# A change to a kernel

A Trainium2 kernel in raw Bass. Each change is traced through the code before it is run; then its result is given, and at the end why.

## The inputs

From the reference program:

~~~python
D_MODEL = 1024
BATCH = 1
SEQ = 256
DEPTH = 1
ATTN_HEAD_DIM = 64
ATTN_HEADS = D_MODEL // ATTN_HEAD_DIM
ATTN_KV_HEADS = ATTN_HEADS // 4
ATTN_GROUP = ATTN_HEADS // ATTN_KV_HEADS
WINDOW = 128
MLSTM_HEADS = 8
MLSTM_V_DIM = D_MODEL // MLSTM_HEADS
MLSTM_QK_DIM = MLSTM_V_DIM // 2
MLSTM_CHUNK = 64
CONV_WIDTH = 4
GATE_SOFTCAP = 15.0
D_FF = ((8 * D_MODEL // 3 + 127) // 128) * 128
FFN_RESIDUAL_WEIGHT = 0.5
NORM_EPS = 1e-6
SZ_AQ = ATTN_HEADS * ATTN_HEAD_DIM
SZ_AK = ATTN_KV_HEADS * ATTN_HEAD_DIM
SZ_AV = ATTN_KV_HEADS * ATTN_HEAD_DIM
SZ_MQ = MLSTM_HEADS * MLSTM_QK_DIM
SZ_MK = MLSTM_HEADS * MLSTM_QK_DIM
SZ_MV = MLSTM_HEADS * MLSTM_V_DIM
SZ_MO = MLSTM_HEADS * MLSTM_V_DIM
SZ_MI = MLSTM_HEADS
SZ_MF = MLSTM_HEADS
SZ_GATES = 2 * D_MODEL
F_OFFSET = SPLIT_POINTS[7]
IN_WIDTH = SPLIT_POINTS[8] + SZ_GATES
MEM_TOKENS = 256
EPS = 1e-6
GLA_HEADS = 4
GLA_DK = 64
GLA_DV = 128
GLA_GATE_RANK = 16
GLA_GATE_NORM = 16.0
GLA_CHUNK = 64
MLA_HEADS = 8
MLA_V = 64
def setup_inputs(seed=0):
    out = dict(first_inputs(seed))
    for name, value in second_inputs(seed + 1).items():
        if name != "x":
            out[name + "_2"] = value
    return out
def setup_inputs(seed=0):
    import zlib
    import numpy as np
    out = dict(_drawn_inputs(seed))
    spreads = {}
    factors = {'attn_sinks': 7.427,
     'mlstm_head_norm': 2.941,
     'norm_mix_2': 3.087,
     'gla_gate_b_2': 2.87,
     'gla_out_norm_2': 7.546,
     'mla_q_a_norm_2': 8.0,
     'mla_kv_a_norm_2': 8.0,
     'mla_q_norm_2': 8.0,
     'mla_k_norm_2': 8.0,
     'norm_xa_2': 8.0,
     'norm_mem_2': 8.0,
     'xa_q_norm_2': 8.0,
     'xa_k_norm_2': 8.0,
     'norm_ffn_2': 13.47,
     'ffn_conv_b_2': 18.749}
    for name, (base, spread) in spreads.items():
        noise = np.random.default_rng([zlib.crc32(name.encode()), seed]).standard_normal(out[name].shape)
        drawn = base * np.exp(spread * noise) if base else spread * noise
        out[name] = __import__('jax').numpy.asarray(drawn.astype(out[name].dtype))
    for name, factor in factors.items():
        out[name] = (out[name] * factor).astype(out[name].dtype)
    return out
~~~

## The kernel

This version passes the check below. Parts that the changes do not touch are left out, as marked.

~~~python
import numpy as np
import concourse.bass as bass
from concourse import mybir
from contextlib import ExitStack
P = 128
T = 256
TB = T // P
D = 1024
DC = D // P
FF = 2816
FC = FF // P
FP = FC // 2
# ... lines 13 to 24 left out
V_HEAD, V_GATEB, V_GLA, V_QA, V_KVA, V_XQ, V_XK, V_MLAQ, V_MLAK = 106, 114, 116, 117, 119, 120, 121, 122, 123
# ... lines 26 to 94 left out
def build(nc, A, consts, out):
    f32, f32r, i32 = mybir.dt.float32, mybir.dt.float32r, mybir.dt.int32
    ALU, ACT = mybir.AluOpType, mybir.ActivationFunctionType
    MUL, ADD, SUB, MAX, MIN = ALU.mult, ALU.add, ALU.subtract, ALU.max, ALU.min
    SLAB0, ACC0, SLABS = first_numbers()
    ctx = ExitStack()
    with ctx:
        def sb(name, shape, dt=f32, scope=ctx):
            return scope.enter_context(nc.sbuf_tensor(name, shape, dt))
        sems = {}
        def S(name):
            name = SHARED.get(name, (name, 0))[0]
            if name not in sems:
                sems[name] = ctx.enter_context(nc.semaphore("s_" + name))
            return sems[name]
        def signal(name, count):
            return S(name), SHARED.get(name, (name, 0))[1] + count
# ... lines 112 to 118 left out
        sq = sb("sq", [P, 4, 512])
        cst = sb("cst", [P, C_ALL])
        vec = sb("vec", [P, 256])
        std = sb("std", [P, 512])
# ... lines 123 to 144 left out
        gq96 = sb("gq96", [P, 96])
# ... lines 146 to 156 left out
        ms7 = sb("ms7", [P, 4])
# ... lines 158 to 160 left out
        a2 = sb("a2", [P, TB])
        rt2 = sb("rt2", [P, TB])
        akv = sb("akv", [P, TB])
        pe2 = sb("pe2", [P, TB])
        pen = sb("pen", [P, TB])
# ... lines 166 to 168 left out
        ssk = sb("ssk", [P, TB, 8])
# ... lines 170 to 233 left out
        with ExitStack() as sc:
            with ExitStack() as s1:
                cqh = sb("cqh", [P, 3, T], f32r, scope=s1)
                cql = sb("cql", [P, 3, T], f32r, scope=s1)
                qt = sb("qt", [P, TB, 768], scope=s1)
# ... lines 239 to 244 left out
            with ExitStack() as s1:
# ... lines 246 to 250 left out
                zg = sb("zg", [P, 512], scope=s1)
# ... lines 252 to 261 left out
        L = [ctx.enter_context(nc.psum_tensor(f"acc{i}", [P, 512], f32)) for i in range(2)]
        Q = [ctx.enter_context(nc.psum_tensor(f"part{i}", [P, 512], f32)) for i in range(6)]
# ... lines 264 to 266 left out
        def col(n, lo=0, hi=P):
            return vec[lo:hi, n:n + 1]
# ... lines 269 to 293 left out
        def by_head(ap, n):
            return ap.rearrange("p (h e) -> p h e", h=n)
# ... lines 296 to 302 left out
        def slab_used(eng, s, i=0, half=1):
            eng.wait_ge(*signal("w_used", 2 * s + half + 1 + 4 * i))
        def acc_freed(eng, n, i=0):
            eng.wait_ge(*signal(f"acc_free{n % 2}", n // 2 + 1 + i))
        def free_sem(n):
            return S(f"acc_free{n % 2}")
# ... lines 309 to 340 left out
        def split_hi(act, s, i=0, only=None):
# ... lines 342 to 355 left out
            for half, (a, b) in enumerate(halves(nk)):
# ... lines 357 to 360 left out
                nc.scalar.activation(wh[:, slot, a * nw:b * nw], raw[:, slot, a * nw:b * nw],
                                     ACT.Copy).then_inc(S("w_hi"), 1)
# ... lines 363 to 381 left out
        def _(sp):
# ... lines 383 to 490 left out
            sp.dma_start(w0[:, :, :].rearrange("p c t -> p (c t)"), rows.broadcast_to([P, 8 * T])).then_inc(S("rows_in"), 16)
# ... lines 492 to 525 left out
        def _(pe):
# ... lines 527 to 545 left out
            def norm_everywhere(st):
                pe.wait_ge(*signal(st + "_hs", 1))
                mm(Q[0][:, 0:T], ones, sq[:, 0, 0:T], start=True, stop=True).then_inc(S(st + "_ss"), 1)
# ... lines 549 to 643 left out
            def feed_forward(up, down, st, between=None, tokens=False):
                s, n = SLAB0[up], ACC0[up]
                opening(up, st, ah, al)
                for r in range(2):
                    pe.wait_ge(free_sem(n + r), (n + r - 2) // 2 + 2)
                    product(s + r, 1, 8, n + r, ah, al, narrow=(2, Q[5 if st == "n8" else 4]) if r == 0 else None)
                with pe.Fori(2, FP) as i:
                    for r in range(2):
                        pe.wait_ge(free_sem(n + r), (n + r - 2) // 2 + 1 + i)
# ... lines 653 to 737 left out
            banks, slot = (L[(n + 1) % 2], Q[5]), VALUES % 2
# ... lines 739 to 755 left out
            def a_scores(u, h):
                g, blk = u // 2, u % 2
                p0, hd = 64 * (h % 2), 4 * g + h
                return (aq[p0:p0 + 64, hd // 2, blk * P:(blk + 1) * P],
                        akd[p0:p0 + 64, g, 0:(blk + 1) * P])
# ... lines 761 to 846 left out
            def key_sums():
                pe.wait_ge(*signal("la_sq", 1))
                for b in range(TB):
                    mm(Q[1][:, b:b + 1], sq[:, 2, b * P:(b + 1) * P], ones[:, 0:1], start=b == 0, stop=True,
# ... lines 851 to 856 left out
            def query_sums():
                pe.wait_ge(*signal("kv_rd", 1))
                acc_freed(pe, ACC0["w2"] + 1)
                for c in range(2):
                    for b in range(TB):
                        ins = mm(Q[1][:, 2 + b:3 + b], sq[:, 3, c * T + b * P:c * T + (b + 1) * P], ones[:, 0:1],
                                 start=c + b == 0, stop=c == 1, skip_group_check=True)
# ... lines 864 to 869 stand in the diff
                ins.then_inc(S("gl_z"), 1)
            def latent_hook(k):
                if k == 1:
                    norm_sums("n5")
                elif k == 3:
# ... lines 875 to 897 left out
            s, n = SLAB0["uq"], ACC0["uq"]
            lo_ready(pe, s, 0, 1)
            acc_freed(pe, ACC0["w2"] + 1)
            for j in range(4):
                if j == 2:
                    query_sums()
                open_acc(n + j)
                t, dst = slice((j % 2) * P, (j % 2 + 1) * P), L[(n + j) % 2][:, 0:384]
                for k in range(2):
                    w = slice(k * 768 + (j // 2) * 384, k * 768 + (j // 2 + 1) * 384)
                    mm(dst, cqh[:, k, t], wh[:, s % 2, w], start=k == 0, stop=False)
                    mm(dst, cql[:, k, t], wh[:, s % 2, w], start=False, stop=False)
                    ins = mm(dst, cqh[:, k, t], wl[:, s % 2, w], start=False, stop=k == 1)
                if j < 3:
                    ins.then_inc(S("uq_ps"), 1)
# ... lines 913 to 915 left out
            def head_transposes(i):
                b, g = i // 2 % 2, i // 4
                if i >= 6:
                    pe.wait_ge(*signal("kq_in", i - 3))
                for h in range(4):
                    c = (4 * g + h) * 96
                    ins = nc.tensor.transpose(HEAD_BANKS[i][0:96, h * P:(h + 1) * P], (qt if i % 2 else kt)[:, b, c:c + 96], ident)
# ... lines 923 to 929 stand in the diff
                    ins = mm(Q[h % 2][:, (h // 2) * 256:(h // 2) * 256 + (blk + 1) * P],
                             qh[0:96, 4 * g + h, blk * P:(blk + 1) * P], kh[0:96, 4 * g + h, 0:(blk + 1) * P],
                             start=True, stop=True, skip_group_check=True)
                ins.then_inc(S("ml_sc"), 1)
# ... lines 934 to 939 left out
            def ml_outputs(u):
                g, blk = u // 2, u % 2
                pe.wait_ge(*signal("ml_pt", u + 1))
                pe.wait_ge(*(signal("ml_yo", u) if u >= 1 else signal("kq_in", 8)))
                for pair in range(2):
                    for b in range(blk + 1):
                        for odd in range(2):
                            h = 2 * pair + odd
                            c = (4 * g + h) * 64
                            ins = mm(Q[4][64 * odd:64 * odd + 64, pair * P:(pair + 1) * P], vm[:, b, c:c + 64],
                                     probT2[:, b, h * P:(h + 1) * P], start=pair + b == 0, stop=b == blk, skip_group_check=True)
                ins.then_inc(S("ml_pv"), 1)
            def gl_scores():
                acc_freed(pe, ACC0["gg"] + 1)
                pe.wait_ge(*signal("kq_in", 8))
# ... lines 955 to 1006 left out
                        o = (h * TB + b) * P
                        ins = nc.tensor.transpose(bank[:, o:o + P], xkt[:, r, (b * 2 + h) * P:(b * 2 + h + 1) * P], ident)
                ins.then_inc(S("xk_T"), 1)
            def at(*steps):
                return lambda k: [step() for when, step in steps if when == k]
            s, n = SLAB0["gg"], ACC0["gg"]
# ... lines 1013 to 1021 stand in the diff
            open_acc(n + 2)
            product(s + 2, 0, 8, n + 2, ah, al, before=at(*[(4, lambda i=i: head_transposes(i)) for i in range(4, 8)]))
            ml_transposes(0)
            open_acc(n + 3)
            product(s + 3, 0, 8, n + 3, ah, al, tokens=True,
# ... lines 1027 to 1061 left out
            def xq_sums(r):
# ... lines 1063 to 1065 left out
                for c in range(2):
                    for b in range(TB):
                        h = 2 * r + c
                        ins = mm(Q[1][:, b * 4 + h:b * 4 + h + 1], sq[:, 2 + r, c * T + b * P:c * T + (b + 1) * P], ones[:, 0:1],
# ... lines 1070 to 1121 left out
        def _(act):
            A_ = nc.scalar.activation
            def norm_part(st, g, ready, j, src=xT, xh=ah):
                ready(act, j)
                for c in (2 * j, 2 * j + 1):
                    ins = A_(xh[:, c, :], src[:, c, :], ACT.Copy, scale=col(g + c))
                ins.then_inc(S(st + "_hi"), 1)
                ins = A_(sq[:, j, :], pairs(src, j), ACT.Square, scale=1.0 / 32)
                if st == "n5":
                    for c in (2 * j, 2 * j + 1):
                        ins = A_(xn[:, c, :], src[:, c, :], ACT.Square, scale=col(V_FIN32 + c))
# ... lines 1133 to 1142 left out
            def norm_root(st):
# ... lines 1144 to 1146 left out
                elif st in WIDE:
                    act.wait_ge(*signal(st + "_ss", 1))
                    A_(std[:, 0:T], Q[0][:, 0:T], ACT.Sqrt, bias=eps).then_inc(S(st + "_sd"), 1)
# ... lines 1150 to 1155 left out
            def stage_loop(name, nslabs, evac, st=None):
                s, n = SLAB0[name], ACC0[name]
                def body(i, last):
                    for r in range(2):
# ... lines 1160 to 1165 left out
                        if evac is not None:
                            slab_used(act, s + r, i)
                            evac(i, r)
                looped(act, nslabs // 2, body, peel=st is not None and nslabs > 2)
            def feed_forward(up, down, st, conv=False, part=None, between=None):
                s, n = SLAB0[up], ACC0[up]
                def body(i, last):
# ... lines 1173 to 1189 left out
                    A_(rpair(hh, i), hid[:, :], ACT.Copy).then_inc(S(up + "_hh"), 1)
# ... lines 1191 to 1204 left out
            def attention(st, units, prob, probT, sinks=False):
# ... lines 1206 to 1214 left out
                def transposed(u):
# ... lines 1216 to 1218 left out
                    for b in range(units[u]):
                        ins = A_(probT[:, b, :], Q[2 + b][:, :], ACT.Copy)
                    ins.then_inc(S(st + "_pt"), 1)
                return exps, transposed
            def split_hi_first(half):
                if half:
                    loaded(act, 0)
                nc.scalar.activation(wh[:, 0, half * 1024:(half + 1) * 1024], raw[:, 0, half * 1024:(half + 1) * 1024],
                                     ACT.Copy).then_inc(S("w_hi"), 1)
# ... lines 1228 to 1231 left out
            def first_hi(j):
                act.wait_ge(*signal("x_ps", j + 1))
                for c in range(2):
                    ins = A_(ah[:, 2 * j + c, :], X_BANKS[j][:, c * T:(c + 1) * T], ACT.Copy, scale=col(V_FFN1 + 2 * j + c))
# ... lines 1236 to 1255 left out
            def copies_and_sines(q):
                if q == 0:
                    for j in range(4):
                        A_(pairs(xT, j), X_BANKS[j][:, :], ACT.Copy).then_inc(S("x_ok"), 1)
# ... lines 1260 to 1273 left out
            def sigmoid(m):
                name, v, dst, k = ("wmo", V_BMO, sigo, m - 8) if m < 12 else ("wg", V_BG, gate, m - 12)
                acc_freed(act, ACC0[name] + k)
                for half in range(2):
                    c = 2 * k + half
                    ins = A_(dst[:, c, :], stmp[:, k % 2, half * T:(half + 1) * T], ACT.Sigmoid, bias=col(v + c))
# ... lines 1280 to 1286 left out
            def m_squares(g):
                act.wait_ge(*signal("m_num", g + 1))
                h0, n = M_HEADS[g][0], len(M_HEADS[g])
                for b in range(TB):
                    ins = A_(by_head(mtok[:, b, h0 * P:(h0 + n) * P], n), numer(g, b)[:, :, 0:P], ACT.Square)
# ... lines 1292 to 1294 left out
            for m in range(MIX):
# ... lines 1296 to 1322 left out
                elif m == 17:
                    act.wait_ge(*signal("at_yo", 8))
                    for j in range(4):
                        A_(pairs(eh, j), pairs(aq, j), ACT.Copy).then_inc(S("at_hi"), 1)
# ... lines 1327 to 1337 left out
            for j in range(4):
                act.wait_ge(*signal("mo_y", j + 1))
                A_(pairs(bh, j), pairs(xn, j), ACT.Copy).then_inc(S("mo_hi"), 1)
            split_hi(act, s + 4)
            s = SLAB0["pm"]
            for k in range(4):
                split_hi(act, s + k + 1)
                act.wait_ge(*signal("mg", k + 1))
                A_(pairs(ch, k), mgs[:, :], ACT.Copy).then_inc(S("mg_hi"), 1)
            updating("wo", lambda j: norm_part("n3", V_FFN2, from_accs("wo"), j))
            def memory_hi(q):
                if q == 0:
                    act.wait_ge(*signal("mem_in", 16))
                    for b in range(TB):
                        if b:
                            act.wait_ge(*signal("mem_sq", b))
                        A_(stmp[:, :, :].rearrange("p a t -> p (a t)"), memraw[:, b, :], ACT.Square, scale=1.0 / 32,
                           accum_out=ms7[:, b:b + 1]).then_inc(S("mem_sq"), 1)
                elif q < 3:
                    for j in (2 * q - 2, 2 * q - 1):
                        act.wait_ge(*signal("mem_ps", j + 1))
                        for c in range(2):
                            ins = A_(mo[:, 2 * j + c, :], Q[2 + j][:, c * T:(c + 1) * T], ACT.Copy, scale=col(V_MEM + 2 * j + c))
# ... lines 1361 to 1364 left out
            slab_used(act, s)
            A_(cqh[:, 2, :], L[n % 2][:, 0:T], ACT.Copy, scale=col(V_KVA))
            act.wait_ge(*signal("n5_ps", 3))
            A_(sq[:, 2, 0:T], L[n % 2][:, 0:T], ACT.Square, scale=P ** -0.5).then_inc(S("la_sq"), 1)
            split_hi(act, s + 2)
            act.wait_ge(*signal("mem_sq", 2))
            A_(ms7[:, 2:4], ms7[:, 0:2], ACT.Sqrt, bias=eps).then_inc(S("mem_sd"), 1)
# ... lines 1372 to 1376 left out
            act.wait_ge(*signal("kv_e", 1))
            A_(rt2[:, :], e2[:, :], ACT.Sqrt).then_inc(S("kv_sd"), 1)
            split_hi(act, SLAB0["uq"])
            slab_used(act, s + 1)
            n += 1
# ... lines 1382 to 1387 stand in the diff
                else:
                    slab_used(act, SLAB0["ukv"])
                A_(sq[:, j // 2, j % 2 * 256:j % 2 * 256 + 256].rearrange("p (h e) -> p h e", h=4), by_head(Q[2 + j][:, :], 4)[:, :, 0:64],
                   ACT.Square).then_inc(S("k_sq"), 1)
            def query_squares(j):
                if j < 3:
                    act.wait_ge(*signal("uq_ps", j + 1))
                else:
                    slab_used(act, SLAB0["uq"])
                A_(qsq[:, j, 0:384], L[(ACC0["uq"] + j) % 2][:, 0:384], ACT.Square).then_inc(S("q_sq"), 1)
            def values_in(j):
                b, g = j % 2, j // 2
                A_(by_head(vm[:, b, g * 256:(g + 1) * 256], 4), by_head(Q[2 + j][:, :], 4)[:, :, 64:P], ACT.Copy,
# ... lines 1401 to 1407 stand in the diff
                    ins = A_(qh[0:96, 4 * g:4 * g + 4, b * P:(b + 1) * P], x, ACT.Copy)
                else:
                    ins = A_(kh[0:96, 4 * g:4 * g + 4, b * P:(b + 1) * P], x, ACT.Copy, scale=gk1[0:96, :])
                ins.then_inc(S("kq_in"), 1)
            def token_out(name, k, dst, scale, func=ACT.Copy):
                n = ACC0[name] + k
                slab_used(act, SLAB0[name] + k)
                for b in range(TB):
                    ins = A_(dst(b), L[n % 2][:, b * 256:(b + 1) * 256], func, scale=scale[:, b:b + 1])
                ins.then_inc(free_sem(n), 1)
# ... lines 1418 to 1423 left out
            def ml_transposed(u):
# ... lines 1425 to 1427 left out
                for b in range(u % 2 + 1):
                    ins = A_(probT2[:, b, :], Q[b][:, :], ACT.Copy)
# ... lines 1430 to 1437 left out
            act.wait_ge(*signal("akv", 1))
# ... lines 1439 to 1444 left out
            act.wait_ge(*signal("k_ms", 1))
            A_(rk[:, :, :], ssk[:, :, :], ACT.Sqrt, bias=eps, scale=1.0 / 96).then_inc(S("k_sd"), 1)
            split_hi(act, g0 + 1)
            act.wait_ge(*signal("gl_zr", 1))
            A_(lg[:, :], zg[:, :], ACT.Abs).then_inc(S("gl_l"), 1)
            act.wait_ge(*signal("gl_l", 1))
            A_(lg[:, :], lg[:, :], ACT.Exp, scale=-1.0).then_inc(S("gl_l"), 1)
            act.wait_ge(*signal("gl_l", 2))
            A_(lg[:, :], lg[:, :], ACT.Ln, bias=1.0).then_inc(S("gl_l"), 1)
# ... lines 1454 to 1460 stand in the diff
            act.wait_ge(*signal("gl_cum", 2))
            A_(dec[:, :], cum[:, :].rearrange("p (n c) -> p n c", n=8)[:, :, 63], ACT.Exp, scale=1.0 / 16)
            A_(lg[:, :], cum[:, :], ACT.Exp, scale=1.0 / 16).then_inc(S("gl_e"), 1)
            act.wait_ge(*signal("gl_e", 1))
            act.wait_ge(*signal("gl_d", 1))
            A_(cum[:, :], cum[:, :], ACT.Exp, scale=-1.0 / 16).then_inc(S("gl_e"), 1)
            A_(zg[:, :], zg[:, :], ACT.Exp, scale=-1.0 / 16).then_inc(S("gl_e"), 1)
# ... lines 1468 to 1476 left out
            A_(ketok[:, :, :].rearrange("p b c -> p (b c)"), Q[5][:, :], ACT.Copy).then_inc(S("gl_ketok"), 1)
# ... lines 1478 to 1487 left out
            for b in range(TB):
                act.wait_ge(*signal("gl_o", b + 1))
                A_(sq[:, b, :], (Q[5], Q[2])[b][:, :], ACT.Square).then_inc(S("gl_sq"), 1)
# ... lines 1491 to 1493 left out
            def xk_squares(r):
                acc_freed(act, ACC0["xk"] + r)
                A_(sq[:, 2 + r, :], xkt[:, r, :], ACT.Square).then_inc(S("xk_sq"), 1)
# ... lines 1497 to 1499 left out
            def xk_in(r, bank):
                act.wait_ge(*signal("xk_T", r + 1))
                A_(pairs(xkf, r), bank[:, :], ACT.Copy, scale=col(V_XK)).then_inc(S("xk_in"), 1)
            def y_hi(j):
                if j < 2:
                    act.wait_ge(*signal("go_T", j + 1))
                    ins = A_(pairs(ah, j), (Q[3], Q[5])[j][:, :], ACT.Copy, scale=col(V_GLA))
                else:
                    act.wait_ge(*signal("ml_yo", 2 * j - 2))
                    ins = A_(ah[:, 2 * j:2 * j + 2, :], yl[:, j - 2, :, :], ACT.Copy)
# ... lines 1510 to 1534 left out
            def xq_squares(r):
# ... lines 1536 to 1539 left out
                A_(sq[:, 2 + r, :], L[n % 2][:, :], ACT.Square).then_inc(free_sem(n), 1)
# ... lines 1541 to 1545 left out
            def xa_transposed(u):
                act.wait_ge(*signal("xa_tp", u + 1))
                for b in range(TB):
                    ins = A_((probT2, probT3)[u][:, b, :], Q[2 + 2 * u + b][:, :], ACT.Copy)
# ... lines 1550 to 1562 left out
            act.wait_ge(*signal("rho7", 1))
            token_out("xv", 0, lambda b: xv[:, b, 0:256], ms7[:, 2:4])
            xa_transposed(1)
            split_hi(act, s + 4, only=1)
            for j in range(2):
                act.wait_ge(*signal("xa_pv", j + 1))
                A_(pairs(mh, j), Q[j][:, :], ACT.Copy).then_inc(S("xo_hi"), 1)
                if j == 0:
                    token_out("xv", 1, lambda b: xv[:, b, 256:512], ms7[:, 2:4])
# ... lines 1572 to 1576 left out
            def rows_in(q):
                if q == 0:
                    for k in range(2):
                        act.wait_ge(*signal("res_ps", 2 * k + 1))
                        A_(xtok[:, k, 0:512], Q[1 + 2 * k][:, :], ACT.Copy).then_inc(S("rows_a"), 1)
            feed_forward("f3u", "f3d", "n8", conv=True, between=rows_in)
        @block.vector
        def _(dve):
# ... lines 1585 to 1590 left out
            def norm_low(st, g, j, src=xT, xh=ah, xl=al):
                dve.wait_ge(*signal(st + "_hi", j + 1))
                for c in (2 * j, 2 * j + 1):
                    ins = V.scalar_tensor_tensor(xl[:, c, :], src[:, c, :], col(g + c), f(xh[:, c, :]), MUL, SUB)
# ... lines 1595 to 1605 left out
            def norm_factor(st):
                dve.wait_ge(*signal(st + "_sd", 1))
                if st in WIDE:
                    V.reciprocal(rstd[:, 0:T], std[:, 0:T]).then_inc(S(st + "_rs"), 1)
                    dve.wait_ge(*signal(st + "_rs", 1))
                    return
                V.reciprocal(rcol[:, 0:2], root[:, 0:2]).then_inc(S(st + "_rc"), 1)
# ... lines 1613 to 1633 left out
            def feed_forward(up, down, st, conv=False, low=None, between=None):
                s, n = SLAB0[up], ACC0[up]
                def body(i, last):
# ... lines 1637 to 1642 left out
                    slab_used(dve, s, i)
                    gdst = gpad[:, :, 2:T + 2] if conv else two_t(sil[:, :])
                    V.tensor_tensor(gdst, two_t(L[n % 2][:, :]), factor, MUL).then_inc(free_sem(n), 1)
# ... lines 1646 to 1666 left out
                    V.tensor_tensor(hid[:, :], L[(n + 1) % 2][:, :], sil[:, :], MUL).then_inc(free_sem(n + 1), 1)
# ... lines 1668 to 1676 left out
                for q in range(4):
# ... lines 1678 to 1682 left out
                    else:
# ... lines 1684 to 1686 left out
                        V.scalar_tensor_tensor(pairs(xT, q), L[(n + q) % 2][:, :], 0.5, pairs(xT, q),
                                               MUL, ADD).then_inc(free_sem(n + q), 1)
# ... lines 1689 to 1694 left out
            def rows_added(q):
# ... lines 1696 to 1703 left out
                if q < 3:
                    slab_used(dve, s)
                    V.tensor_tensor(xtok[:, :, c], acc, xtok[:, :, c], ADD).then_inc(free_sem(n), 1)
                    return
                for b in range(TB):
# ... lines 1709 to 1712 left out
                    V.tensor_tensor(xtok[:, b, c], (L[n % 2], Q[5])[b][:, 0:T], xtok[:, b, c], ADD).then_inc(S("res"), 1)
            def add_to_x(name, s, n):
                def evac(i, r):
                    slab_used(dve, s + r, i)
                    V.tensor_tensor(rpair(xT, i * 2 + r), L[(n + r) % 2][:, :], rpair(xT, i * 2 + r), ADD)\
                        .then_inc(free_sem(n + r), 1)
# ... lines 1719 to 1796 left out
            def scaled_out(name, k, dst):
                slab_used(dve, SLAB0[name] + k)
                V.tensor_tensor(dst, two_t(L[(ACC0[name] + k) % 2][:, :]), factor, MUL).then_inc(free_sem(ACC0[name] + k), 1)
# ... lines 1800 to 1821 left out
            for c in range(2):
                for e in range(2):
                    for to in range(2):
                        ins = V.tensor_scalar(akd[64 * to:64 * to + 64, 2 * c + e, :],
                                              stmp[64 * e:64 * e + 64, 0, c * T:(c + 1) * T],
                                              col(V_BK + c, 64 * e, 64 * e + 64), None, ADD)
            ins.then_inc(S("keys"), 1)
            split_lo(dve, s + 2)
            slab_used(dve, s + 1)
            banks = (L[(n + 1) % 2], Q[5])
# ... lines 1832 to 1835 left out
            ins.then_inc(free_sem(n + 1), 1)
            def y_first(u, bank):
                g, blk = u // 2, u % 2
                return V.tensor_copy(aq[:, 2 * g:2 * g + 2, blk * P:(blk + 1) * P],
# ... lines 1840 to 1845 left out
            def values_out(k):
                slab_used(dve, SLAB0["wmv"] + k)
                for b in range(TB):
                    ins = V.scalar_tensor_tensor(mv[:, b, 2 * k:2 * k + 2, 0:P],
                                                 by_head(L[(ACC0["wmv"] + k) % 2][:, b * 256:(b + 1) * 256], 2),
                                                 rcol[:, b:b + 1], by_head(bmv[:, k * 256:(k + 1) * 256], 2), MUL, ADD)
                ins.then_inc(free_sem(ACC0["wmv"] + k), 1)
# ... lines 1853 to 1857 left out
            def conv(c):
                part = std[:, (c % 2) * T:(c % 2 + 1) * T]
                for j in range(4):
                    x, w = pad[:, c, j:j + T], col(V_MCONV + j * 8 + c)
# ... lines 1862 to 1867 left out
            def m_gates():
                dve.wait_ge(*signal("m_e", 2))
                link(V.tensor_tensor_scan(Gc[:, :], cst[0:8, C_ONE:C_ONE + 1].broadcast_to([8, T]), lse[:, :], 0.0, MUL, ADD))
                V.scalar_tensor_tensor(ai[:, :], ti[:, 0:T], 15.0, Gc[:, :], MUL, ADD).then_inc(S("m_a"), 1)
                dve.wait_ge(*signal("m_a", 1))
                V.tensor_tensor_scan(Mx[:, :], cst[0:8, C_ONE:C_ONE + 1].broadcast_to([8, T]), ai[:, :], 0.0, MUL, MAX)\
# ... lines 1874 to 1881 left out
            def m_sums(g):
# ... lines 1883 to 1894 left out
                for b in range(TB):
                    ins = V.tensor_reduce(ssm[:, b, heads], by_head(mtok[:, b, h0 * P:(h0 + n) * P], n),
                                          axis=mybir.AxisListType.X, op=ADD)
                link(ins)
            def m_normed():
                dve.wait_ge(*signal("m_sd", 1))
                link(V.reciprocal(ssm[:, :, :], ssm[:, :, :]))
                for g, heads in enumerate(M_HEADS):
                    h0, n = heads[0], len(heads)
                    for b in range(TB):
                        ins = V.tensor_tensor(by_head(mtok[:, b, h0 * P:(h0 + n) * P], n), numer(g, b)[:, :, 0:P],
                                              across(ssm[:, b, h0:h0 + n], P), MUL)
                    ins.then_inc(S("m_y"), 1)
            def m_gated():
                for j in range(4):
                    dve.wait_ge(*signal("mo_T", j + 1))
                    for c in range(2):
                        h = 2 * j + c
                        ins = V.scalar_tensor_tensor(xn[:, h, :], Q[j][:, c * T:(c + 1) * T], col(V_HEAD + h), sigo[:, h, :], MUL, MUL)
# ... lines 1914 to 1950 left out
            def attention_out(k):
                slab_used(dve, SLAB0["pa"] + k)
                V.tensor_tensor(pairs(gate, k), L[(ACC0["pa"] + k) % 2][:, :], pairs(gate, k), MUL)\
                    .then_inc(free_sem(ACC0["pa"] + k), 1)
# ... lines 1955 to 1972 left out
            for k in range(4):
                s, n = SLAB0["pm"] + k, ACC0["pm"] + k
                split_lo(dve, s + 1)
                slab_used(dve, s)
                V.tensor_tensor(mgb[:, :], L[n % 2][:, :], pairs(gate, 4 + k), MUL).then_inc(free_sem(n), 1)
# ... lines 1978 to 1982 left out
            def memory_lo(q):
                if q == 0:
                    dve.wait_ge(*signal("mem_sq", 2))
                    V.tensor_scalar(e7[:, :], ms7[:, 0:2], EPS, EPS, ADD, MUL).then_inc(S("e7"), 1)
                elif q < 3:
                    for j in (2 * q - 2, 2 * q - 1):
                        dve.wait_ge(*signal("mem_hi", j + 1))
                        for c in range(2):
                            k = 2 * j + c
                            ins = V.scalar_tensor_tensor(mlo[:, k, :], Q[2 + j][:, c * T:(c + 1) * T], col(V_MEM + k), f(mo[:, k, :]), MUL, SUB)
# ... lines 1993 to 1996 left out
            slab_used(dve, s)
            dve.wait_ge(*signal("la_sq", 1))
            V.tensor_copy(kr[32:64, :], L[n % 2][32:64, T:512]).then_inc(S("kpe"), 1)
            V.scalar_tensor_tensor(cql[:, 2, :], L[n % 2][:, 0:T], col(V_KVA), f(cqh[:, 2, :]), MUL, SUB).then_inc(S("la_lo"), 1)
# ... lines 2001 to 2005 left out
            V.reciprocal(rcol[:, 0:4], root[:, 0:4]).then_inc(S("n5_rc"), 1)
# ... lines 2007 to 2012 left out
            V.tensor_tensor(kpt[:, :, :], Q[1][:, 64:128].rearrange("p (b e) -> p b e", b=TB),
                            gk32[:, :].rearrange("p (a e) -> p a e", a=1).broadcast_to([P, TB, 32]), MUL).then_inc(S("kv_rd"), 1)
# ... lines 2015 to 2018 left out
            V.reciprocal(a2[:, :], e2[:, :])
            V.tensor_tensor(pen[:, :], pe2[:, :], rho2[:, :], MUL)
            V.tensor_tensor(ktmp[:, :, 0:16], kpt[:, :, 16:32], sinT[:, :, 0:16], MUL)
            link(V.tensor_tensor(ktmp[:, :, 16:32], kpt[:, :, 0:16], sinT[:, :, 16:32], MUL))
            link(V.tensor_tensor(kpt[:, :, :], kpt[:, :, :], cosT[:, :, :], MUL))
# ... lines 2024 to 2066 stand in the diff
            query_in(3)
            dve.wait_ge(*signal("k_sd", 1))
            link(V.reciprocal(rk[:, :, :], rk[:, :, :]))
            for b in range(TB):
                V.tensor_scalar(alf[:, b, :], rk[:, b, :], akv[:, b:b + 1], None, MUL)
# ... lines 2072 to 2074 left out
            for b in range(TB):
                k8 = by_head(kt[:, b, :], 8)
                V.tensor_tensor(k8[:, :, 64:96], kpt[:, b:b + 1, :].broadcast_to([P, 8, 32]), across(bet[:, b, :], 32), MUL)
                for g in range(2):
                    ins = V.tensor_tensor(k8[:, 4 * g:4 * g + 4, 0:64], by_head(Q[2 + 2 * g + b][:, :], 4)[:, :, 0:64],
                                          across(alf[:, b, 4 * g:4 * g + 4], 64), MUL)
            ins.then_inc(S("kt"), 1)
            acc_freed(dve, ACC0["uq"] + 2)
            acc_freed(dve, ACC0["uq"] + 3)
            q8 = qt[:, :, :].rearrange("p b (h e) -> p b h e", h=8)
            tr = stmp[:, 0, :].rearrange("p (b h e) -> p b h e", b=TB, h=8)
            def by_token(t, lo, hi):
                return t[:, :, lo:hi].rearrange("p b (a e) -> p b a e", a=1).broadcast_to([P, TB, 8, hi - lo])
# ... lines 2088 to 2090 left out
            V.tensor_tensor(q8[:, :, :, 64:96], q8[:, :, :, 64:96], tr, ADD).then_inc(S("qt"), 1)
            split_lo(dve, g0 + 1)
            dve.wait_ge(*signal("gl_l", 3))
            link(V.scalar_tensor_tensor(zg[:, :], zg[:, :], 0.0, lg[:, :], MIN, SUB))
            for c in range(2):
                V.tensor_tensor_scan(cum[:, c * T:(c + 1) * T], cst[:, C_RESET:C_RESET + T], zg[:, c * T:(c + 1) * T],
                                     0.0, MUL, ADD).then_inc(S("gl_cum"), 1)
            dve.wait_ge(*signal("gl_cum", 2))
            c8 = cum[:, :].rearrange("p (n c) -> p n c", n=8)
            V.tensor_tensor(zg[:, :].rearrange("p (n c) -> p n c", n=8), c8, c8[:, :, 63:64].broadcast_to([P, 8, 64]), SUB)\
                .then_inc(S("gl_d"), 1)
            for j in range(4):
                sums(ssq[:, j % 2, j // 2 * 4:j // 2 * 4 + 4], qsq[:, j, 0:384], 4).then_inc(S("q_ss"), 1)
            dve.wait_ge(*signal("q_ss", 4))
            dve.wait_ge(*signal("eq", 1))
            for b in range(TB):
                ins = V.tensor_scalar(ssq[:, b, :], ssq[:, b, :], eq[:, b:b + 1], None, ADD)
            ins.then_inc(S("q_ms"), 1)
            split_lo(dve, g0 + 2)
            dve.wait_ge(*signal("q_sd", 1))
            link(V.reciprocal(nF[:, :, :], nF[:, :, :]))
            link(V.tensor_scalar(nF[:, :, :], nF[:, :, :], -1.0, None, MUL))
            def ml_maxima(u):
                g, blk = u // 2, u % 2
                w = (blk + 1) * P
                mask = cst[:, C_OWN2:C_OWN2 + P] if blk == 0 else cst[:, C_OWN2 - P:C_OWN2 + P]
# ... lines 2117 to 2119 left out
                for h in range(4):
                    V.tensor_tensor_reduce(out=prob2[:, u % 2, h, 0:w], in0=Q[h % 2][:, (h // 2) * 256:(h // 2) * 256 + w],
                                           in1=mask, scale=nF[:, blk, 4 * g + h:4 * g + h + 1], scalar=3.0e38,
                                           op0=ADD, op1=MIN, accum_out=rmx[:, u % 2, h:h + 1]).then_inc(S("ml_mx"), 1)
            def ml_divided(u):
                w = (u % 2 + 1) * P
                dve.wait_ge(*signal("ml_ex", 4 * u + 4))
                link(V.reciprocal(rin[:, u % 2, :], rsm[:, u % 2, :]))
# ... lines 2128 to 2130 left out
            def ml_leave(u):
                g, blk = u // 2, u % 2
                dve.wait_ge(*signal("ml_pv", u + 1))
                V.tensor_copy(yl[:, g, :, blk * P:(blk + 1) * P], two_t(Q[4][:, 0:256])).then_inc(S("ml_yo"), 1)
            def gl_masks():
                dve.wait_ge(*signal("gl_att", 1))
                dve.wait_ge(*signal("att0", 1))
                gmask = cst[:, C_GLA:C_GLA + P].bitcast(i32).rearrange("p (a c) -> p a c", a=1).broadcast_to([P, 4, P])
# ... lines 2139 to 2141 left out
            def gl_state(k):
# ... lines 2143 to 2146 left out
                for e in range(2):
                    p0 = 64 * e
                    for c in range(2):
                        o = stt_[p0:p0 + 64, k, c, :]
                        x = bank[p0:p0 + 64, c * 256 + e * P:c * 256 + (e + 1) * P]
                        if k == 0:
                            ins = V.tensor_copy(o, x)
                        else:
                            ins = V.scalar_tensor_tensor(o, stt_[p0:p0 + 64, k - 1, c, :], dec[p0:p0 + 64, 4 * c + k:4 * c + k + 1],
# ... lines 2156 to 2161 stand in the diff
            def gl_normed():
                for e in range(2):
                    dve.wait_ge(*signal("gl_sq", e + 1))
                    sums(gss[:, e, :], sq[:, e, :], 4).then_inc(S("gl_ss"), 1)
# ... lines 2166 to 2170 left out
            def gl_gated():
                dve.wait_ge(*signal("gl_sd", 1))
                dve.wait_ge(*signal("sog", 1))
                link(V.reciprocal(grs[:, :, :], grs[:, :, :]))
# ... lines 2175 to 2181 left out
            def xk_sums(r):
                dve.wait_ge(*signal("xk_sq", r + 1))
                link(sums(xss[:, r, :], sq[:, 2 + r, :], 4))
                V.scalar_tensor_tensor(xss[:, r, :].rearrange("p (b h) -> p b h", b=TB), xss[:, r, :].rearrange("p (b h) -> p b h", b=TB),
                                       1.0 / P, across(e7[:, :], 2), MUL, ADD).then_inc(S("xk_ms"), 1)
            def xk_scaled(r):
                dve.wait_ge(*signal("xk_sd", r + 1))
                link(V.reciprocal(rxk[:, r, :], rxk[:, r, :]))
                V.tensor_tensor(by_head(xkt[:, r, :], 4), by_head(xkt[:, r, :], 4), across(rxk[:, r, :], P), MUL)\
                    .then_inc(S("xk_y"), 1)
            def xk_out(r):
                n = ACC0["xk"] + r
                slab_used(dve, SLAB0["xk"] + r)
                V.tensor_copy(xkt[:, r, :], L[n % 2][:, :]).then_inc(free_sem(n), 1)
            def y_lo(j):
                dve.wait_ge(*signal("y_hi", j + 1))
                if j < 2:
                    ins = V.scalar_tensor_tensor(pairs(al, j), (Q[3], Q[5])[j][:, :], col(V_GLA), f(pairs(ah, j)), MUL, SUB)
# ... lines 2200 to 2202 left out
            slab_used(dve, g0 + 1)
            for k, (o, e) in enumerate(((ki, cum), (ke, zg))):
                dve.wait_ge(*signal("gl_e", k + 2))
                ins = V.tensor_tensor(o[:, :, :], two_t(L[(n0 + 1) % 2][:, :]), two_t(e[:, :]), MUL)
            ins.then_inc(free_sem(n0 + 1), 1)
# ... lines 2208 to 2210 left out
            slab_used(dve, g0 + 2)
            V.tensor_tensor(qd[:, :, :], two_t(L[n0 % 2][:, :]), two_t(lg[:, :]), MUL).then_inc(free_sem(n0 + 2), 1)
# ... lines 2213 to 2262 left out
            def xq_in(r):
                n = ACC0["xq"] + r
                slab_used(dve, SLAB0["xq"] + r)
                V.tensor_scalar(pairs(xqt, r), L[n % 2][:, :], col(V_XQ), None, MUL).then_inc(S("xq_y"), 1)
# ... lines 2267 to 2272 left out
            def xa_divided(u):
                dve.wait_ge(*signal("xa_ex", 4 * u + 4))
                link(V.reciprocal(rin[:, u, :], rsm[:, u, :]))
# ... lines 2276 to 2291 left out
            link(V.reciprocal(nF3[:, :, :], nF3[:, :, :]))
# ... lines 2293 to 2301 left out
            def xo_added(k):
                n = ACC0["xo"] + k
                slab_used(dve, SLAB0["xo"] + k // 2, half=k % 2)
                V.tensor_tensor(pairs(xT, k), L[n % 2][:, :], pairs(xT, k), ADD).then_inc(free_sem(n), 1)
# ... lines 2306 to 2322 left out
        def _(pool):
            G = nc.gpsimd
            def norm_pairs(st):
                for j in range(1, 4):
# ... lines 2327 to 2329 left out
                    G.tensor_tensor(sq[:, 0, :], sq[:, 0, :], sq[:, j, :], ADD).then_inc(S(st + "_ps"), 1)
# ... lines 2331 to 2334 left out
            def norm_halves(st):
                pool.wait_ge(*signal(st + "_ps", 3))
                G.tensor_tensor(sq[:, 0, 0:T], sq[:, 0, 0:T], sq[:, 0, T:512], ADD).then_inc(S(st + "_hs"), 1)
# ... lines 2338 to 2400 left out
~~~

## The check

Each version is built for the chip and then run in the instruction-level simulator with its race detector on. The run must end, and the outputs must be finite and agree with the reference within bounds. A version can fail by a data race, a semaphore race, a deadlock, NaN or inf, wrong values, a read of memory that it has not written, or a refusal by the build. The simulator fills memory that was never written with NaN and refuses most reads of bytes that still belong to an earlier tile.

## Change 1, to the kernel above

~~~diff
--- before.py
+++ after.py
@@ -864,6 +864,7 @@
                 ins.then_inc(S("qs_ps"), 1)
             def gate_logits():
                 acc_freed(pe, ACC0["w2"])
+                pe.wait_ge(*signal("n5_gs", 1))
                 for c in range(2):
                     ins = mm(Q[0][:, c * T:(c + 1) * T], w2g[0:16, c * P:(c + 1) * P], alr,
                              start=c == 0, stop=True, skip_group_check=True)
@@ -902,6 +903,8 @@
                 if j == 2:
                     query_sums()
                 open_acc(n + j)
+                if j >= 2:
+                    pe.wait_ge(*signal("q_sq", j - 1))
                 t, dst = slice((j % 2) * P, (j % 2 + 1) * P), L[(n + j) % 2][:, 0:384]
                 for k in range(2):
                     w = slice(k * 768 + (j // 2) * 384, k * 768 + (j // 2 + 1) * 384)
@@ -923,7 +926,7 @@
                 ins.then_inc(S("kq_T"), 1)
             def ml_scores(u):
                 g, blk = u // 2, u % 2
-                pe.wait_ge(*signal("kq_in", 8 if g else 2 + 2 * blk))
+                pe.wait_ge(*signal("kq_in", 8 if g else 3 + blk))
                 if u >= 1:
                     pe.wait_ge(*signal("ml_pt", u))
                 for h in range(4):
@@ -1011,12 +1014,16 @@
                 return lambda k: [step() for when, step in steps if when == k]
             s, n = SLAB0["gg"], ACC0["gg"]
             open_acc(n)
+            pe.wait_ge(*signal("q_sq", 3))
             product(s, 0, 8, n, ah, al, tokens=True)
             pe.wait_ge(*signal("kt", 1))
+            head_transposes(0)
+            head_transposes(2)
             pe.wait_ge(*signal("qt", 1))
-            for i in range(4):
-                head_transposes(i)
+            head_transposes(1)
+            head_transposes(3)
             open_acc(n + 1)
+            pe.wait_ge(*signal("q_sq", 4))
             product(s + 1, 0, 8, n + 1, ah, al)
             ml_scores(0)
             open_acc(n + 2)
@@ -1382,6 +1389,9 @@
             for c in range(2):
                 A_(cqh[:, c, :], L[n % 2][:, c * T:(c + 1) * T], ACT.Copy, scale=col(V_QA + c))
             A_(sq[:, 3, :], L[n % 2][:, :], ACT.Square, scale=1.0 / 16).then_inc(S("lq_sq"), 1)
+            act.wait_ge(*signal("n5_sp", 1))
+            act.wait_ge(*signal("n5_rs", 1))
+            A_(std[:, 0:T], Q[0][:, T:512], ACT.Copy).then_inc(S("n5_gs"), 1)
             def key_squares(j):
                 if j < 3:
                     act.wait_ge(*signal("uk_ps", j + 1))
@@ -1401,7 +1411,7 @@
                    scale=akv[:, b:b + 1]).then_inc(S("vm"), 1)
             def heads_in(i):
                 b, g = i // 2 % 2, i // 4
-                act.wait_ge(*signal("kq_T", i + 1))
+                act.wait_ge(*signal("kq_T", (1, 3, 2, 4)[i] if i < 4 else i + 1))
                 bank = (Q[0], Q[1], Q[4], Q[5], Q[2], Q[3], Q[4], Q[5])[i]
                 x = by_head(bank[0:96, :], 4)
                 if i % 2:
@@ -1454,7 +1464,7 @@
             act.wait_ge(*signal("rho2", 1))
             token_out("gg", 0, lambda b: gv[:, b, 0:256], rho2)
             split_hi(act, g0 + 2)
-            for i in range(4):
+            for i in (0, 2, 1, 3):
                 heads_in(i)
             act.wait_ge(*signal("q_ms", 1))
             A_(nF[:, :, :], ssq[:, :, :], ACT.Sqrt).then_inc(S("q_sd"), 1)
@@ -2024,43 +2034,45 @@
             link(V.tensor_tensor(kpt[:, :, :], kpt[:, :, :], ktmp[:, :, :], ADD))
             dve.wait_ge(*signal("n5_sp", 1))
             V.tensor_copy(rstd[:, 0:T], Q[0][:, 0:T]).then_inc(S("n5_rs"), 1)
-            V.tensor_copy(std[:, 0:T], Q[0][:, T:512])
             dve.wait_ge(*signal("n5_rs", 1))
             V.tensor_tensor(alr, L[n % 2][0:16, T:512], rstd[0:16, 0:T], MUL).then_inc(free_sem(n), 1)
-            dve.wait_ge(*signal("kv_sd", 1))
-            V.reciprocal(akv[:, :], rt2[:, :]).then_inc(S("akv"), 1)
-            dve.wait_ge(*signal("mem_sd", 1))
-            V.reciprocal(ms7[:, 2:4], ms7[:, 2:4]).then_inc(S("rho7"), 1)
             split_lo(dve, SLAB0["uq"])
             dve.wait_ge(*signal("lq_sq", 1))
             n += 1
             for c in range(2):
                 ins = V.scalar_tensor_tensor(cql[:, c, :], L[n % 2][:, c * T:(c + 1) * T], col(V_QA + c), f(cqh[:, c, :]), MUL, SUB)
             ins.then_inc(free_sem(n), 1)
+            dve.wait_ge(*signal("kv_sd", 1))
+            V.reciprocal(akv[:, :], rt2[:, :]).then_inc(S("akv"), 1)
+            dve.wait_ge(*signal("mem_sd", 1))
+            V.reciprocal(ms7[:, 2:4], ms7[:, 2:4]).then_inc(S("rho7"), 1)
             def sums(dst, src, n):
                 return V.tensor_reduce(dst, by_head(src, n), axis=mybir.AxisListType.X, op=ADD)
+            def query_in(j):
+                b, g, n = j % 2, j // 2, ACC0["uq"] + j
+                if j < 3:
+                    dve.wait_ge(*signal("uq_ps", j + 1))
+                else:
+                    slab_used(dve, SLAB0["uq"])
+                V.tensor_tensor(by_head(qt[:, b, g * 384:(g + 1) * 384], 4), by_head(L[n % 2][:, 0:384], 4),
+                                gq96[:, :].rearrange("p (a e) -> p a e", a=1).broadcast_to([P, 4, 96]), MUL).then_inc(free_sem(n), 1)
             for j in range(4):
                 dve.wait_ge(*signal("k_sq", j + 1))
                 sums(ssk[:, j % 2, j // 2 * 4:j // 2 * 4 + 4], sq[:, j // 2, j % 2 * 256:j % 2 * 256 + 256], 4).then_inc(S("k_ss"), 1)
+            query_in(0)
             dve.wait_ge(*signal("k_ss", 4))
             for b in range(TB):
                 ins = V.tensor_scalar(ssk[:, b, :], ssk[:, b, :], a2[:, b:b + 1], pen[:, b:b + 1], MUL, ADD)
             ins.then_inc(S("k_ms"), 1)
+            query_in(1)
             dve.wait_ge(*signal("gl_z", 1))
             for c in range(2):
                 ins = V.tensor_scalar(zg[:, c * T:(c + 1) * T], Q[0][:, c * T:(c + 1) * T], col(V_GATEB + c), None, ADD)
             ins.then_inc(S("gl_zr"), 1)
-            def query_in(j):
-                b, g, n = j % 2, j // 2, ACC0["uq"] + j
-                dve.wait_ge(*signal("q_sq", j + 1))
-                V.tensor_tensor(by_head(qt[:, b, g * 384:(g + 1) * 384], 4), by_head(L[n % 2][:, 0:384], 4),
-                                gq96[:, :].rearrange("p (a e) -> p a e", a=1).broadcast_to([P, 4, 96]), MUL).then_inc(free_sem(n), 1)
             g0, n0 = SLAB0["gg"], ACC0["gg"]
-            query_in(0)
             split_lo(dve, g0, only=0)
-            query_in(1)
+            query_in(2)
             split_lo(dve, g0, only=1)
-            query_in(2)
             dve.wait_ge(*signal("qs_ps", 1))
             link(V.scalar_tensor_tensor(eq[:, :], vv[:, 0:2], EPS, Q[1][:, 2:4], MUL, ADD))
             V.tensor_scalar(eq[:, :], eq[:, :], 96 * EPS, None, MUL).then_inc(S("eq"), 1)
@@ -2100,6 +2112,7 @@
             V.tensor_tensor(zg[:, :].rearrange("p (n c) -> p n c", n=8), c8, c8[:, :, 63:64].broadcast_to([P, 8, 64]), SUB)\
                 .then_inc(S("gl_d"), 1)
             for j in range(4):
+                dve.wait_ge(*signal("q_sq", j + 1))
                 sums(ssq[:, j % 2, j // 2 * 4:j // 2 * 4 + 4], qsq[:, j, 0:384], 4).then_inc(S("q_ss"), 1)
             dve.wait_ge(*signal("q_ss", 4))
             dve.wait_ge(*signal("eq", 1))
@@ -2156,6 +2169,7 @@
                                                          x, MUL, ADD)
                 ins.then_inc(S("gl_S"), 1)
             def final_normed(chunks):
+                dve.wait_ge(*signal("n5_gs", 1))
                 for c in chunks:
                     ins = V.scalar_tensor_tensor(xT[:, c, :], xT[:, c, :], col(V_FINAL + c), std[:, 0:T], MUL, MUL)
                 ins.then_inc(S("final"), 1)
~~~

### Trace

1. The diff, hunk by hunk.
 - `gate_logits` (PE): adds a wait on `n5_gs` 1 before the matmuls into `Q[0]`.
 - `uq` loop (PE): for j = 2, 3 adds a wait on `q_sq` j-1, after `open_acc(n + j)`, before bank `L[(n+j)%2]` is rewritten.
 - `ml_scores` (PE): the `kq_in` threshold for g = 0 becomes `3 + blk` (3, 4) instead of 2, 4.
 - `gg` section (PE): waits `q_sq` 3 and 4 before the first two `gg` products; the transposes run in the order 0, 2 (after `kt`), 1, 3 (after `qt`).
 - ACT: after `lq_sq`, waits `n5_sp`, `n5_rs`, then copies `Q[0][:, T:512]` to `std[:, 0:T]`, incrementing `n5_gs`.
 - `heads_in` (ACT): `kq_T` thresholds (1, 3, 2, 4) for i < 4; call order 0, 2, 1, 3.
 - DVE: the `std` copy is removed; `akv` and `rho7` move behind the `cql` writes; `query_in` waits for `uq_ps` or the slab in place of `q_sq`, and is called earlier.
 - DVE `ssq` sums: wait on `q_sq` j+1.
 - DVE `final_normed`: wait on `n5_gs` 1.

2. The new semaphore `n5_gs`. `S(name)` creates it on first use unless `SHARED` maps it; that table is left out. The one incrementer is the ACT copy, by 1. Waiters are PE `gate_logits` and DVE `final_normed`, both at 1. There are 256 semaphores on the core, of which some are reserved; the count in use is not printed.

3. The `std` copy on ACT. It reads `Q[0][:, T:512]`, which `n5_sp` announced to the DVE before. Is there a bank collision with the DVE read `V.tensor_copy(rstd[:, 0:T], Q[0][:, 0:T])`? The Trainium skill says ScalarE and VectorE on one bank and quadrant at once collide, reads included. The ACT wait on `n5_rs` 1 comes from that very copy's completion, so the two are ordered. The next PE write of `Q[0]` is `gate_logits`, now behind `n5_gs`. Source and destination are fp32 and ACT may read PSUM.
 The earlier `std` users: ACT `Sqrt` and DVE `reciprocal` in WIDE norms, and `conv`'s `part`, all DVE or ACT work of earlier stages. The DVE's `n5_rs` completes after them in its queue, and the DVE had waited on `_sd` for ACT's own in `norm_factor` before that. Readers are in `final_normed`, behind `n5_gs`. `std[:, 0:T]` could be rewritten by `norm_root` for a WIDE stage; that hazard existed with the DVE writer as well and lies much later on the ACT queue.

4. Can ACT's new waits lock? `n5_rs` needs the DVE to reach its `rstd` copy, which follows the `kpt` work and `n5_sp`. Before it the DVE waits for `kv_rd` inputs, `n5_sd`-type signals and `kv_e`-side work. ACT at that point has already issued `kv_sd`, `split_hi(uq)` and `lq_sq`. DVE needs from ACT nothing later than that there: the `n5_sp` producer is PE, ahead of the `uq` products. The old DVE waited for `kv_sd` after this point; now `lq_sq` comes first, and ACT issues `lq_sq` before its new waits. `cql` therefore proceeds and frees the bank. `kv_sd` precedes `lq_sq` on ACT, and `mem_sd` precedes both. No cycle shows.

5. The moved `akv`. Users: ACT `act.wait_ge(*signal("akv", 1))`, and DVE's own `alf` much later. Does anything between the old and new places need `akv`? `split_lo(uq)`, `lq_sq`, `cql`: none. `a2` and `pen` are written earlier without a link, as before; their readers come behind `k_ss` 4.

6. `query_in` moved. It reads `L[n%2][:, 0:384]` once PE has filled it: `uq_ps` j+1 for j < 3, where `if j < 3: ins.then_inc(S("uq_ps"), 1)`, and `slab_used` for j = 3. ACT's `query_squares(j)` waits on the same signals and reads the same bank and quadrants. Formerly `query_in` waited for `q_sq` j+1, the completion of ACT's square, so the two reads were ordered. Now nothing orders them: for j = 0, after `uq_ps` 1, ACT may run `A_(qsq[:, 0, 0:384], L[...][:, 0:384], ACT.Square)` while the DVE runs `V.tensor_tensor(..., by_head(L[n % 2][:, 0:384], 4), ...)`. Is there any other order between them?

7. Order through other waits, j = 0. Before `query_in(0)` the DVE has waited on `k_sq` 4, which ACT's `key_squares(3)` raises. The order of ACT's `key_squares` and `query_squares` calls lies in the left-out lines 1418 to 1423. If ACT did query_squares(0) ahead of the last key square, `k_sq` 4 would order j = 0: ACT completes strictly FIFO. The `k_sq` wait cannot cover j = 3 unless all squares precede it.

8. j = 1: the DVE waits only on its own `k_ss` and on `uq_ps` 2. j = 2: `gl_z` 1 (PE) and `uq_ps` 3. PE's `open_acc(n+2)` is followed by the new `q_sq` 1, and j = 3 by `q_sq` 2; so `uq_ps` 3 implies `q_sq` 1 and `slab_used` (uq) implies `q_sq` 2. That orders squares 0 and 1, not square 2 against `query_in(2)` or square 3 against `query_in(3)`.
 For j = 3, `query_in(3)` follows `dve.wait_ge(*signal("k_sd", 1))`? The listing puts `query_in(3)` before that wait. Before it stands `eq`, from `qs_ps`, a PE signal. None comes from ACT's `q_sq` 4, and the new waits for `q_sq` in the `ssq` sums stand much later. The author's own waits `q_sq` 3 and 4 on PE before `gg` banks confirm that squares may outlast `query_in`'s free.

9. Does `split_lo` close it? `split_lo(dve, g0, only=0)` and `only=1` presumably wait on `w_hi` from ACT's `split_hi(g0)`; the function bodies are left out. `split_lo(g0, only=1)` stands after `query_in(2)`, so it could order square 3 only if ACT's `split_hi(g0)` is queued after `query_squares(3)`. For square 2, `split_lo(g0, only=0)` before `query_in(2)` would do it if ACT's half 0 came after `query_squares(2)`. In the old code `query_in(2)` with `q_sq` 3 stood after `only=1`. These ACT positions lie in left-out lines between 1418 and 1444.

10. Is two-engine reading of one bank counted as a fault? The check counts a PSUM bank conflict among data races, and the Trainium skill lists ScalarE read with VectorE read in one bank and quadrant as `PSUM_COLLISION`. The same code shows cases of paired readers. `memory_lo` waits `mem_hi` on ACT's read of `Q[2 + j]`; `kpe` and `cql` wait `la_sq`; `cql` waits `lq_sq`. But does the passing code contain unordered shared reads? `k8` products read `Q[2+2g+b][..., 0:64]` and ACT `values_in` reads `[..., 64:P]` of the same banks: `values_in` waits for nothing printed but follows `akv`, and increments `vm`; the DVE's `kt` products printed after `k_sd`, an ACT signal whose place follows lines 1439 to 1444, so they are probably ordered. The DVE's `y_lo` waits `y_hi`. Every printed pair is serialised.

11. Transposes. `head_transposes(0)` and `(2)` use even i, so `kt`; 1 and 3 use `qt`. `kq_T` counts: i=0→1, 2→2, 1→3, 3→4, matching thresholds (1, 3, 2, 4). Banks i=0..3 are `Q[0], Q[1], Q[4], Q[5]`, distinct. `kt` (8 heads, b) is complete at `kt` 1. `Q[0]` was read by `zg` before `kt` on the DVE, `Q[1]` by `eq`, also before.

12. `heads_in` order 0, 2, 1, 3. `kq_in` 1: kh b=0; 2: kh b=1; 3: qh b=0; 4: qh b=1. `ml_scores(0)` needs kh and qh b=0: 3. `ml_scores(1)`: 4. It writes `Q[0]`, `Q[1]`, emptied by i = 0 and i = 1, counts 1 and 3. For i ≥ 6 `kq_in` i-3: i=6 needs 3, to free `Q[4]` (i=2, count 2), passes; i=7 needs 4, `Q[5]` (i=3, count 4), right.

13. PE waits `q_sq` 3 and 4 and deadlock. `q_sq` 3 requires ACT to do square 2 on `uq_ps` 3, which PE issues before. `q_sq` 4 needs `slab_used(uq)`, ahead too. ACT's `heads_in` come later than its squares. `ssq` sums behind `q_sq` are correct. No cycle.

14. Weighing. Semaphore counts, transposes and the `std` move hold. The weak place is `query_in` against `query_squares`: the same bank of `L`, ACT and DVE both released by `uq_ps` or the slab count, with `q_sq` removed; squares 2 and 3 have no printed order. Only unseen ACT order through `w_hi` or `k_sq` could close it, and the square-3 pair has little to lean on but `split_lo` after `split_hi`. Two reads of the same bank are a bank conflict by the skill's rule. The forecast is a data race of that kind; the remaining doubt is whether the check flags read against read.

Verdict before the run: it fails with a data race (chance of passing: 42 in 100).

### Result

The version failed with a data race.

~~~text
PsumBankConflict: PSUM bank conflict (core 0): Activation READ(acc0) and the earlier DVE READ(acc0) both use PSUM bank 0, partitions 0-31, and nothing orders them: the earlier instruction is DVE instruction #675 and engine Activation is only synchronized with DVE instructions through #668.
Prior Instruction I-9032 : DVE TensorTensor wait:S[s_mixer2_pe]>=10 out=[dt.float32@qt_set:[[1536, 128], [1, 384]]] in=[dt.float32@acc0_set:[[512, 128], [1, 384]], dt.float32@gq96_set:[[96, 128], [0, 4], [1, 96]]] op=AluOpType.mult  update:S[s_acc_free0]++1
Current Instruction I-7571 : ACT Activation wait:S[s_mixer2_pe]>=10 out=[dt.float32@xn_set:[[2048, 128], [1, 384]]] in=[dt.float32@acc0_set:[[512, 128], [1, 384]], 0, 1, 0] func=ActivationFunctionType.Square  update:S[s_mixer2_act]++1
~~~

## Trying a fix

Steps 6 to 8 found it: `query_in` lost its wait on `q_sq`. The pair is likely j = 0: DVE #675 and the Activation Square both read acc0, each after `s_mixer2_pe` >= 10 only. Restoring `q_sq` j+1 orders all four pairs.

~~~diff
--- before.py
+++ after.py
@@ -2051,8 +2051,5 @@
             def query_in(j):
                 b, g, n = j % 2, j // 2, ACC0["uq"] + j
-                if j < 3:
-                    dve.wait_ge(*signal("uq_ps", j + 1))
-                else:
-                    slab_used(dve, SLAB0["uq"])
+                dve.wait_ge(*signal("q_sq", j + 1))
                 V.tensor_tensor(by_head(qt[:, b, g * 384:(g + 1) * 384], 4), by_head(L[n % 2][:, 0:384], 4),
                                 gq96[:, :].rearrange("p (a e) -> p a e", a=1).broadcast_to([P, 4, 96]), MUL).then_inc(free_sem(n), 1)
~~~

Each DVE read now follows the matching square, and through it the PE product; the earlier call places stay. The new risk is a cycle with ACT: `query_in(0)` precedes `k_ms`, and `query_in(1)` precedes `gl_zr`. No `query_squares` call is printed from ACT's `k_ms` wait to `heads_in`, so the squares likely all come before it and need neither signal. A hidden second fault in the `std` move or the transposes is the main doubt. Chance of passing: 80 in 100.

The patched version passed the check.

The run confirms that `q_sq` j+1 closes the reported conflict and that no cycle arises; the patched version was not run on a chip. It does not show which j raced; j = 0, and the place of ACT's squares before its `k_ms` wait, rest on left-out lines. The patch cures the fault and gives up the overlap of the two reads. The `q_sq` waits before the `ssq` sums now repeat ones the DVE has already made.

## Why change 1 failed

The deciding rule is in the Trainium skill's PSUM page and in the message: ScalarE and VectorE must not access one bank and quadrant together, reads included. Before the change, `dve.wait_ge(*signal("q_sq", j + 1))` in `query_in` protected this pair. On a chip, `PSUM_COLLISION` and wrong data are to be expected where the two reads overlap; this version was not run on one.

The trace in hindsight. The forecast was right. Step 6 decided it: without `q_sq`, nothing printed orders the DVE read against ACT's square.

Step 8 is false in "That orders squares 0 and 1": PE's `q_sq` 1 and 2 waits precede the products j = 2 and 3, while `query_in(0)` and `query_in(1)` wait `uq_ps` 1 and 2. Those pairs stay unordered by it too. Step 10's "Every printed pair is serialised" is not shown; the step itself calls the `values_in` pair "probably ordered". Step 7's placing of ACT's calls in lines 1418 to 1423 is not shown either: left-out lines 1430 to 1437 could hold them as well, and step 9 allows for that.

Steps 4, 7, 9 and 13 lean on left-out ACT or PE lines. The first result settles that read against read is flagged and that unseen order did not close the reported pair. The patched version passed with the `std` move, the new transpose order and the earlier `query_in` calls still in place, so the check found no fault in them.

To carry over. When a wait on another engine's completion is replaced by a wait on the common producer, check whether both engines access the same PSUM bank and quadrant; ScalarE and VectorE accesses there, reads included, need an order between themselves.
